# A change to a kernel

A Trainium2 kernel in raw Bass. Each change is traced through the code before it is run; then its result is given, and at the end why.

## The inputs

From the reference program:

~~~python
D_MODEL = 1024
BATCH = 1
SEQ = 256
DEPTH = 2
HEAD_DIM = 64
D_ATTN = D_MODEL // 2
N_Q_HEADS = D_ATTN // HEAD_DIM
N_KV_HEADS = 2
Q_PER_KV = N_Q_HEADS // N_KV_HEADS
D_KV = N_KV_HEADS * HEAD_DIM
D_FOURIER = D_MODEL - D_ATTN
N_FOURIER_GROUPS = 8
FOURIER_GROUP = D_FOURIER // N_FOURIER_GROUPS
D_IN = D_ATTN + 2 * D_KV + D_FOURIER
D_MIX = D_ATTN + D_FOURIER
WINDOW = 128
BLOCK = 128
ROPE_THETA = 500000.0
ROT_DIM = HEAD_DIM // 4
D_FF = 3584
N_EXPERTS = 8
TOP_K = 2
EPS = 1e-6
N_DENSE = (DEPTH + 1) // 2
N_MOE = DEPTH // 2
kernel_name = "hybrid_swa_fnet_moe_encoder"
_drawn_inputs = setup_inputs
def setup_inputs(seed: int = 0) -> dict:
    key = jax.random.key(seed)
    ks = jax.random.split(key, 20)
    f32 = jnp.float32
    def nrm(k, shape, scale):
        return jax.random.normal(k, shape, f32) * scale
    def gain(k, shape):
        return 1.0 + 0.1 * jax.random.normal(k, shape, f32)
    offsets = jax.random.randint(ks[1], (BATCH, 1), 0, 1024, dtype=jnp.int32)
    positions = jnp.arange(SEQ, dtype=jnp.int32)[None, :] + offsets
    return {
        "x": jax.random.normal(ks[0], (BATCH, SEQ, D_MODEL), f32),
        "positions": positions,
        "norm_mix": gain(ks[2], (DEPTH, D_MODEL)),
        "w_in": nrm(ks[3], (DEPTH, D_MODEL, D_IN), D_MODEL ** -0.5),
        "q_norm": gain(ks[4], (DEPTH, HEAD_DIM)),
        "k_norm": gain(ks[5], (DEPTH, HEAD_DIM)),
        "sink": nrm(ks[6], (DEPTH, N_Q_HEADS), 0.5),
        "w_fmix": nrm(ks[7], (DEPTH, N_FOURIER_GROUPS, FOURIER_GROUP, FOURIER_GROUP), FOURIER_GROUP ** -0.5),
        "g_attn_out": gain(ks[8], (DEPTH, D_ATTN)),
        "g_fourier_out": gain(ks[9], (DEPTH, D_FOURIER)),
        "w_out": nrm(ks[10], (DEPTH, D_MIX, D_MODEL), D_MIX ** -0.5),
        "norm_ffn": gain(ks[11], (DEPTH, D_MODEL)),
        "ffn_gate": nrm(ks[12], (N_DENSE, D_MODEL, D_FF), D_MODEL ** -0.5),
        "ffn_up": nrm(ks[13], (N_DENSE, D_MODEL, D_FF), D_MODEL ** -0.5),
        "ffn_down": nrm(ks[14], (N_DENSE, D_FF, D_MODEL), D_FF ** -0.5),
        "w_router": nrm(ks[15], (N_MOE, D_MODEL, N_EXPERTS), D_MODEL ** -0.5),
        "e_gate": nrm(ks[16], (N_MOE, N_EXPERTS, D_MODEL, D_FF), D_MODEL ** -0.5),
        "e_up": nrm(ks[17], (N_MOE, N_EXPERTS, D_MODEL, D_FF), D_MODEL ** -0.5),
        "e_down": nrm(ks[18], (N_MOE, N_EXPERTS, D_FF, D_MODEL), D_FF ** -0.5),
    }
def setup_inputs(seed=0):
    import zlib
    import numpy as np
    out = dict(_drawn_inputs(seed))
    spreads = {}
    factors = {'sink': 8.0}
    for name, (base, spread) in spreads.items():
        noise = np.random.default_rng([zlib.crc32(name.encode()), seed]).standard_normal(out[name].shape)
        drawn = base * np.exp(spread * noise) if base else spread * noise
        out[name] = __import__('jax').numpy.asarray(drawn.astype(out[name].dtype))
    for name, factor in factors.items():
        out[name] = (out[name] * factor).astype(out[name].dtype)
    return out
~~~

## The kernel

This version passes the check below. Parts that the changes do not touch are left out, as marked.

~~~python
from contextlib import ExitStack
import concourse.bass as bass
from concourse import mybir
F32 = mybir.dt.float32
F32R = mybir.dt.float32r
I32 = mybir.dt.int32
ALU = mybir.AluOpType
ACT = mybir.ActivationFunctionType
AX_X = mybir.AxisListType.X
P = 128
SEQ, D, DEPTH = 256, 1024, 2
TT = SEQ // P
KD = D // P
HEAD, NQ, NKV = 64, 8, 2
QPK = NQ // NKV
DQ, DKV = NQ * HEAD, NKV * HEAD
DA = DF = D // 2
NH = NQ + NKV
DIN = DQ + 2 * DKV + DF
V0, FO0 = DQ + DKV, DQ + 2 * DKV
HALF = 8
FF, NE = 3584, 8
JF = FF // 512
EPS = 1e-6
SCALE = HEAD ** -0.5
SLOTS = 2 * P
GW = 2048
RAW, SPL = 6, 3
MIXG = 9
JOBG = 6 * JF
C_ID = 0
C_MASK = C_ID + P
C_CS = C_MASK + TT * SEQ
C_CC = C_CS + TT * 2 * SEQ
C_SC = C_CC + P
C_U = C_SC + P
C_ONE = C_U + P
C_IOTA = C_ONE + P
C_LT = C_IOTA + P
C_FREQ = C_LT + NE * NE
C_JOB = C_FREQ + HALF
C_PIDX = C_JOB + NE
C_THR = C_PIDX + 1
C_N = C_THR + NE
TWO_PI = 6.283185307179586
# ... lines 46 to 48 left out
ROUND = 12582912.0
PI_SAFE = 3.1415925
def build_trunk(nc, x, positions, norm_mix, w_in, q_norm, k_norm, sink, w_fmix, g_attn_out,
                g_fourier_out, w_out, norm_ffn, ffn_gate, ffn_up, ffn_down, w_router,
                e_gate, e_up, e_down, consts, out):
    with ExitStack() as ctx:
        def sb(name, shape, dt=F32):
            return ctx.enter_context(nc.sbuf_tensor(name, shape, dt))
        def sem(name):
            return ctx.enter_context(nc.semaphore(name))
        raw = sb("raw", [P, RAW, GW])
        whi = sb("whi", [P, SPL, GW], F32R)
        wlo = sb("wlo", [P, SPL, GW], F32R)
        xs = sb("xs", [P, TT, D])
        hs = sb("hs", [P, TT, D])
        hThi = sb("hThi", [P, KD, SEQ], F32R)
        hTlo = sb("hTlo", [P, KD, SEQ], F32R)
# ... lines 66 to 72 left out
        gain1 = sb("gain1", [P, D])
        gain2 = sb("gain2", [P, D])
# ... lines 75 to 106 left out
        def cols(n, *dims):
            a = small[:, at[0]:at[0] + n]
            at[0] += n
            if len(dims) == 2:
                a = a.rearrange("p (a b) -> p a b", a=dims[0])
            if len(dims) == 3:
                a = a.rearrange("p (a b c) -> p a b c", a=dims[0], b=dims[1])
            return a
        eps = cols(1)
        warm = cols(1)
        ss = cols(TT)
        ssm = cols(2 * TT, TT, 2)
# ... lines 119 to 154 left out
        bank = [ctx.enter_context(nc.psum_tensor(f"bank{i}", [P, 512], F32)) for i in range(8)]
# ... lines 156 to 162 left out
        sq_s, sqd_s, std_s, h_s, hTp_s, hThi_s, hTlo_s = (sem("squares"), sem("squares_dve"), sem("std"), sem("h_ready"), sem("hT_in_psum"),
                                                   sem("hT_hi"), sem("hT_lo"))
# ... lines 165 to 178 left out
        def ffn_sems(tag):
            f = Ffn()
            f.silu, f.act = sem(tag + "silu"), sem(tag + "act_ready")
            f.T, f.hi, f.lo = sem(tag + "actT_in_psum"), sem(tag + "actT_hi"), sem(tag + "actT_lo")
            return f
# ... lines 184 to 198 left out
        def read_jobs(eng):
            eng.wait_ge(job_s, 1)
            return eng.value_load(jobtab[0:1, 3 * NE:3 * NE + 1], min_val=1, max_val=NE)
        def read_job(eng, n):
            return (eng.value_load(jobtab[0:1, bass.ds(n + NE, 1)], min_val=0, max_val=1),
                    eng.value_load(jobtab[0:1, bass.ds(n + 2 * NE, 1)], min_val=0, max_val=NE - 1))
# ... lines 205 to 207 left out
        moe_base = 2 * MIXG + JOBG
        assert moe_base % RAW == 0 and MIXG % SPL == 0 and JOBG % RAW == 0
        @block.sync
        def _(sp):
            sp.dma_start(xs[:, 0, :], x[0, 0:P, :]).then_inc(in_x, 16)
            sp.dma_start(xs[:, 1, :], x[0, P:SEQ, :]).then_inc(in_x, 16)
            sp.dma_start(cst[:, 0:P], consts[:, 0:P]).then_inc(in_id, 16)
            def slot_free(g):
                sp.wait_ge(lo_ready, g - RAW + 1)
            def put(slot, src):
                dst = raw[:, slot, :]
                if len(src.shape) == 3:
                    dst = dst.rearrange("p (k f) -> p k f", k=src.shape[1])
                sp.dma_start(dst, src).then_inc(landed[slot], 16)
            def mix(l):
                b = mix_base[l]
                wi = w_in[l].rearrange("(k p) n -> p k n", p=P)
                wo = w_out[l].rearrange("(k p) n -> p k n", p=P)
                srcs = [wi[:, 4 * h:4 * h + 4, 512 * c:512 * c + 512] for c in range(2) for h in range(2)]
                srcs += [wi[:, :, 1024:DIN]]
                srcs += [wo[:, 4 * h:4 * h + 4, 512 * c:512 * c + 512] for c in range(2) for h in range(2)]
                for i, s in enumerate(srcs):
                    if b + i >= RAW:
                        slot_free(b + i)
                    put((b + i) % RAW, s)
                    if b + i == 1:
                        sp.dma_start(cst[:, P:C_N], consts[:, P:C_N]).then_inc(in_c, 16)
            def ffn(part, base, slot0, wg, wu, wd):
                def up_gran(w, j, h):
                    return w[:, 4 * h:4 * h + 4, bass.ds(j * 512, 512)]
                def down_gran(j, h):
                    return wd[:, bass.ds(j * 4 + 2 * h, 2), :]
                if part == "start":
                    for i, s in enumerate([up_gran(wg, 0, 0), up_gran(wg, 0, 1), up_gran(wu, 0, 0), up_gran(wu, 0, 1)]):
                        slot_free(base + i)
                        put((slot0 + i) % RAW, s)
                    return
                with sp.Fori(0, JF - 1) as j:
                    for c in range(6):
                        slot_free(base + 4 + j * 6 + c)
                        s = [up_gran(wg, j + 1, 0), up_gran(wg, j + 1, 1), down_gran(j, 0), down_gran(j, 1),
                             up_gran(wu, j + 1, 0), up_gran(wu, j + 1, 1)][c]
                        put((slot0 + 4 + c) % RAW, s)
                for h in range(2):
                    slot_free(base + JOBG - 2 + h)
                    put((slot0 + JOBG - 2 + h) % RAW, down_gran(JF - 1, h))
            mix(0)
            for part in ("start", "rest"):
                ffn(part, dense_base, dense_base, ffn_gate[0].rearrange("(k p) n -> p k n", p=P),
                    ffn_up[0].rearrange("(k p) n -> p k n", p=P), ffn_down[0].rearrange("(k p) n -> p k n", p=P))
            mix(1)
            def job(part, n, e):
                w = [w_[0].rearrange("e (k p) n -> e p k n", p=P)[bass.ds(e, 1)].rearrange("e p k n -> (e p) k n")
                     for w_ in (e_gate, e_up, e_down)]
                ffn(part, n * JOBG + moe_base, moe_base, *w)
            def expert_of(n):
                return sp.value_load(jobtab[0:1, bass.ds(n, 1)], min_val=0, max_val=NE - 1)
            job("start", 0, 0)
            njobs = read_jobs(sp)
            with sp.Fori(0, njobs - 1) as n:
                job("rest", n, expert_of(n))
                job("start", n + 1, expert_of(n + 1))
            job("rest", njobs - 1, expert_of(njobs - 1))
            slot_free(njobs * JOBG + moe_base)
            put(moe_base % RAW, e_gate[0, 0].rearrange("(k p) n -> p k n", p=P)[:, 0:4, 0:512])
            for t in range(TT):
                sp.wait_ge(xadd_s, njobs * 4 + 2 * t + 2)
                sp.dma_start(out[0, t * P:(t + 1) * P, :], xs[:, t, :]).then_inc(out_s, 16)
            sp.wait_ge(out_s, 16 * TT)
        @block.gpsimd
        def _(pool):
            nc.gpsimd.memset(eps, EPS).then_inc(eps_set, 1)
            nc.gpsimd.memset(fmixW[:], 0.0).then_inc(fmix_zero, 1)
            for t in range(TT):
                pool.dma_start(posi[:, t:t + 1],
                               positions[0, t * P:(t + 1) * P].rearrange("(p o) -> p o", o=1)).then_inc(in_p, 16)
            pool.wait_ge(fmix_zero, 1)
            def mix_params(l):
                pool.dma_start(qkgain[:, 0:NQ, :], q_norm[l].partition_broadcast(P).unsqueeze(1)
                               .broadcast_to([P, NQ, HEAD])).then_inc(in_mix, 16)
                pool.dma_start(qkgain[:, NQ:NH, :], k_norm[l].partition_broadcast(P).unsqueeze(1)
                               .broadcast_to([P, NKV, HEAD])).then_inc(in_mix, 16)
                pool.dma_start(sinks[:], sink[l].partition_broadcast(P)).then_inc(in_mix, 16)
                for a in range(2):
                    pool.dma_start(fmixW[64 * a:64 * a + 64, :, 64 * a:64 * a + 64],
                                   w_fmix[l].rearrange("(c two) i o -> two i c o", two=2)[a]).then_inc(in_mix, 16)
            def gain(g):
                pool.dma_start(gain1[:], g.partition_broadcast(P)).then_inc(in_gain, 16)
            def gains2(l):
                pool.dma_start(gain2[:, 0:DA], g_attn_out[l].partition_broadcast(P)).then_inc(in_gain2, 16)
                pool.dma_start(gain2[:, DA:D], g_fourier_out[l].partition_broadcast(P)).then_inc(in_gain2, 16)
            mix_params(0)
            gains2(0)
            pool.wait_ge(h_s, TT)
            gain(norm_ffn[0])
            pool.wait_ge(h_s, 2 * TT)
            mix_params(1)
            gains2(1)
            pool.wait_ge(h_s, 3 * TT)
            gain(norm_mix[1])
            pool.wait_ge(h_s, 4 * TT)
            gain(norm_ffn[1])
            pool.wait_ge(w_used, MIXG + JOBG)
            for v in (actThi, actTlo):
                nc.gpsimd.memset(v[:].bitcast(F32), 0.0).then_inc(wrz_s, 1)
            pool.wait_ge(mstd_s, 2)
            pool.dma_start(wr, w_router[0].rearrange("(k p) e -> p k e", p=P)).then_inc(in_wr, 16)
        x_need = {0: 0, 2: 4, 3: 8, 5: 12}
        @block.tensor
        def _(pe):
            def mm(o, a, b, start, stop):
                return nc.tensor.matmul(o, a, b, start=start, stop=stop)
            def mm3(o, ahi, alo, bhi, blo, start, stop):
                mm(o, ahi, bhi, start, False)
                mm(o, ahi, blo, False, False)
                return mm(o, alo, bhi, False, stop)
            def block_of(slot, b, width=512):
                return whi[:, slot, b * width:(b + 1) * width], wlo[:, slot, b * width:(b + 1) * width]
            def norm_T(u):
                if u:
                    pe.wait_ge(hTlo_s, 4 * u)
                else:
                    pe.wait_ge(in_id, 16)
                for t in range(TT):
                    pe.wait_ge(h_s, u * TT + t + 1)
                    for k in range(KD):
                        m = nc.tensor.transpose(bank[k // 2][:, (k % 2) * SEQ + t * P:(k % 2) * SEQ + (t + 1) * P],
                                                hs[:, t, k * P:(k + 1) * P], ident)
                        if t == TT - 1 and k % 2:
                            m.then_inc(hTp_s, 1)
            def hT_split(u, k):
                if k % 2 == 0:
                    pe.wait_ge(hTlo_s, 4 * u + k // 2 + 1)
            def project(g, banks, first, last, u=None):
                pe.wait_ge(lo_ready, g + 1)
                for t in range(TT):
                    for b in range(4):
                        k = (0 if first else 4) + b
                        if u is not None and t == 0:
                            hT_split(u, k)
                        whb, wlb = block_of(g % SPL, b)
                        tok = slice(t * P, (t + 1) * P)
                        m = mm3(bank[banks[t]][:], hThi[:, k, tok], hTlo[:, k, tok], whb, wlb,
                                first and b == 0, last and b == 3)
                m.then_inc(w_used, 1)
            def mix(l):
# ... lines 354 to 361 left out
                for t in range(TT):
                    for k in range(KD):
                        whb, wlb = block_of(g % SPL, k, 256)
                        tok = slice(t * P, (t + 1) * P)
                        m = mm3(bank[t][:, 0:256], hThi[:, k, tok], hTlo[:, k, tok], whb, wlb, k == 0, k == KD - 1)
                m.then_inc(w_used, 1)
# ... lines 368 to 432 left out
            def gate_up(tiles, lhi, llo, g, slot, half, to_bank, tokens=None):
                pe.wait_ge(lo_ready, g + 1)
                for t in range(tiles):
                    for b in range(4):
                        whb, wlb = block_of(slot, b)
                        if tokens and t == 0:
                            tokens(4 * half + b)
                        m = mm3(bank[to_bank + t][:], lhi(4 * half + b, t), llo(4 * half + b, t), whb, wlb,
                                half == 0 and b == 0, half == 1 and b == 3)
                m.then_inc(w_used, 1)
            def act_T(f, tiles, step):
                for t in range(tiles):
                    pe.wait_ge(f.act, step * 2 + (t + 1) * (2 // tiles))
                    for b in range(4):
                        m = nc.tensor.transpose(bank[2 + t][:, b * P:(b + 1) * P], actg[:, t, b * P:(b + 1) * P], ident)
                    m.then_inc(f.T, 2 // tiles)
            def down(f, tiles, step, g, slot, half, first, last):
# ... lines 450 to 460 left out
                m.then_inc(w_used, 1)
            def swiglu(f, tiles, lhi, llo, base, slot0, n7, after_gate0=None, before_last=None, y_free=None,
                       tokens=None):
                def s(i):
                    return (slot0 + i) % SPL
                pe_gate = lambda g, i, half: gate_up(tiles, lhi, llo, g, s(i), half, 0)
                pe_up = lambda g, i, half: gate_up(tiles, lhi, llo, g, s(i), half, 2)
                for half in range(2):
                    gate_up(tiles, lhi, llo, base + half, s(half), half, 0, tokens)
                if after_gate0:
                    after_gate0()
                pe_up(base + 2, 2, 0)
                pe_up(base + 3, 3, 1)
                def body(j, first):
                    b = base + 4 + j * 6
                    pe.wait_ge(f.silu, (n7 + j + 1) * 2)
                    pe_gate(b, 4, 0)
                    act_T(f, tiles, n7 + j)
                    pe_gate(b + 1, 5, 1)
                    down(f, tiles, n7 + j, b + 2, s(6), 0, first, False)
                    down(f, tiles, n7 + j, b + 3, s(7), 1, False, False)
                    pe_up(b + 4, 8, 0)
                    pe_up(b + 5, 9, 1)
                if y_free:
                    y_free()
                body(0, True)
                with pe.Fori(1, JF - 1) as j:
                    body(j, False)
                if before_last:
                    before_last(0)
                act_T(f, tiles, n7 + JF - 1)
                if before_last:
                    before_last(1)
                down(f, tiles, n7 + JF - 1, base + JOBG - 2, s(JOBG - 2), 0, False, False)
                down(f, tiles, n7 + JF - 1, base + JOBG - 1, s(JOBG - 1), 1, False, True)
            def dense():
                norm_T(2)
                tok = lambda t: slice(t * P, (t + 1) * P)
                swiglu(dn, TT, lambda k, t: hThi[:, k, tok(t)], lambda k, t: hTlo[:, k, tok(t)],
                       dense_base, dense_base, 0, y_free=lambda: pe.wait_ge(x_s, 4),
                       tokens=lambda k: hT_split(2, k))
            def gather(half, sel, done):
                for k in range(4 * half, 4 * half + 4):
                    for t in range(TT):
                        m = mm(bank[half][:, (k % 4) * P:(k % 4 + 1) * P], hs[:, t, k * P:(k + 1) * P],
                               sel[:, t, :], t == 0, t == TT - 1)
                m.then_inc(done, 1)
            def scatter(sel, y, b0, done):
                for t in range(TT):
                    for c in range(2):
                        mm(bank[b0 + 2 * t + c][:], sel[:, t * P:(t + 1) * P], y[:, c * 512:(c + 1) * 512],
                           True, True).then_inc(done, 1)
            def router():
                norm_T(5)
                pe.wait_ge(wrl_s, 1)
                for k in range(KD):
                    hT_split(5, k)
                    for i, (a, b) in enumerate([(0, 0), (0, 1), (1, 0), (1, 1)]):
                        w = (actThi, actTlo)[a][:].rearrange("p t b s -> p (t b) s")[:, k, :]
                        m = mm(bank[4][:, 0:SEQ], w, (hThi, hTlo)[b][:, k, :], k == 0 and i == 0, k == KD - 1 and i == 3)
                m.then_inc(lg_s, 1)
                pe.wait_ge(lgc_s, 1)
                for t in range(TT):
                    m = nc.tensor.transpose(bank[5][:, t * NE:(t + 1) * NE], lgT[:, t * P:(t + 1) * P], ident[0:NE, 0:NE])
                m.then_inc(lt_s, 1)
                pe.wait_ge(d_s, 1)
                o = lambda i: bank[6][:, i * NE:(i + 1) * NE]
                mm(o(0), upper, both[:, 0, :], True, True)
                mm(o(1), upper, both[:, 1, :], True, False)
                mm(o(1), ones, both[:, 0, :], False, True)
                mm(o(2), ones, both[:, 0, :], True, False)
                mm(o(2), ones, both[:, 1, :], False, True).then_inc(cnt_s, 1)
                pe.wait_ge(sel_s, 1)
                for half in range(2):
                    gather(half, selG, gth_s)
                pe.wait_ge(diag_s, 8)
                for i in range(2):
                    mm(bank[2 + i][:], ones, diag[:, 4 * i:4 * i + 4, :], True, True).then_inc(row_s, 1)
# ... lines 539 to 543 left out
            with pe.Fori(0, njobs) as n:
                two, before = read_job(pe, n)
                def scatter_last():
                    pe.wait_ge(yc_s, n * 2 + 2)
                    pe.wait_ge(gst_s, n + 1)
                    scatter(selS, ysb, 4, sca_s)
                def gather_next(half):
                    if half == 0:
                        pe.wait_ge(sel_s, n + 2)
                        pe.wait_ge(mo.silu, (n + 1) * 2 * JF)
                    gather(half, selG, gth_s)
                def job_split(k):
                    if k % 4 == 0:
                        pe.wait_ge(xlo_s, n * 2 + k // 4 + 1)
                def job(tiles):
                    swiglu(mo, tiles, lambda k, t: xThi[:, t, k, :], lambda k, t: xTlo[:, t, k, :],
                           n * JOBG + moe_base, moe_base, n * JF, after_gate0=scatter_last,
                           before_last=gather_next, y_free=lambda: pe.wait_ge(xadd_s, n * 4 + 4),
                           tokens=job_split)
                with pe.If(two == 1):
# ... lines 564 to 575 left out
                with pe.Else():
                    job(1)
            pe.wait_ge(yc_s, njobs * 2 + 2)
            pe.wait_ge(gst_s, njobs + 1)
            scatter(selS, ysb, 4, sca_s)
        @block.scalar
        def _(act):
            act.dma_start(gain1[:], norm_mix[0].partition_broadcast(P)).then_inc(in_gain0, 16)
            def split_hi(g, off, lap):
                act.wait_ge(landed[off % RAW], (lap + 1) * 16)
                if not isinstance(g, int) or g >= SPL:
                    act.wait_ge(w_used, g - SPL + 1)
                nc.scalar.activation(whi[:, off % SPL, :], raw[:, off % RAW, :], ACT.Copy).then_inc(hi_ready, 1)
            def his(*gs):
                for g in gs:
                    split_hi(g, g, g // RAW)
            def warm_sqrt():
                nc.scalar.activation(warm, eps, ACT.Sqrt)
            def norm_stats(u):
                v = {0: 1, 2: 2, 3: 3, 5: 4}[u]
                if u == 0:
                    act.wait_ge(eps_set, 1)
                    warm_sqrt()
                    act.wait_ge(in_x, 32)
                else:
                    warm_sqrt()
                    act.wait_ge(hTp_s, 4 * u)
                    act.wait_ge(x_s, x_need[u] - 1)
                nc.scalar.activation(hs[:, 0, :], xs[:, 0, :], ACT.Square, accum_out=ss[:, 0:1]).then_inc(sq_s, 1)
                act.wait_ge(sq_s, v)
                act.wait_ge(sqd_s, v)
                nc.scalar.activation(ss, ss, ACT.Sqrt, bias=eps, scale=1.0 / D).then_inc(std_s, 1)
            def hT_hi(u):
                for b in range(4):
                    act.wait_ge(hTp_s, 4 * u + b + 1)
                    nc.scalar.activation(hThi[:, 2 * b:2 * b + 2, :].rearrange("p k s -> p (k s)"), bank[b][:],
                                         ACT.Copy).then_inc(hThi_s, 1)
            def copy(o, i, s):
                return nc.scalar.activation(o, i, ACT.Copy).then_inc(s, 1)
            def mix(l):
# ... lines 616 to 633 left out
                q = qss.rearrange("p a b -> p (a b)")
                nc.scalar.activation(q, q, ACT.Sqrt, bias=eps, scale=1.0 / HEAD).then_inc(qstd_s, 1)
                if l == 0:
                    act.wait_ge(trig_in, 2)
# ... lines 638 to 678 left out
                sm = ssm.rearrange("p a b -> p (a b)")
                nc.scalar.activation(sm, sm, ACT.Sqrt, bias=eps, scale=1.0 / DA).then_inc(mstd_s, 1)
                hT_hi(3 * l + 1)
                his(b + 8)
            def actT_hi(f, tiles, step):
                for t in range(tiles):
                    act.wait_ge(f.T, step * 2 + (t + 1) * (2 // tiles))
                    nc.scalar.activation(actThi[:, t].rearrange("p b s -> p (b s)"), bank[2 + t][:],
                                         ACT.Copy).then_inc(f.hi, 2 // tiles)
            def swiglu(f, tiles, base, off0, lap0, n7, start=None, before_last=None, done=0):
                def sp_(i, extra=0):
                    split_hi(base + i + extra * 6, off0 + i, lap0 + (off0 % RAW + i) // RAW + extra)
                def silu(granules):
                    act.wait_ge(w_used, granules)
                    for t in range(tiles):
                        nc.scalar.activation(actg[:, t, :], bank[t][:], ACT.Silu).then_inc(f.silu, 2 // tiles)
                for i in range(done, 2):
                    sp_(i)
                if start:
                    start()
                sp_(2)
                silu(base + 2)
                sp_(3)
                sp_(4)
                sp_(5)
                with act.Fori(0, JF - 1) as j:
                    sp_(6, j)
                    actT_hi(f, tiles, n7 + j)
                    sp_(7, j)
                    silu(base + j * 6 + 6)
                    sp_(8, j)
                    sp_(9, j)
                    sp_(10, j)
                    sp_(11, j)
                if before_last:
                    sp_(JOBG - 12, 2)
                    before_last(0)
                actT_hi(f, tiles, n7 + JF - 1)
                if before_last:
                    before_last(1)
            mix(0)
            norm_stats(2)
            his(dense_base)
            hT_hi(2)
            swiglu(dn, TT, dense_base, dense_base, dense_base // RAW, 0, done=1)
            mix(1)
            act.wait_ge(in_wr, 16)
            act.wait_ge(wrz_s, 2)
            nc.scalar.activation(actThi[:].rearrange("p t b s -> p (t b) s")[:, :, 0:NE], wr, ACT.Copy).then_inc(wrc_s, 1)
            norm_stats(5)
            hT_hi(5)
            his(moe_base)
            act.wait_ge(lg_s, 1)
            copy(lgT, bank[4][0:NE, 0:SEQ], lgc_s)
            act.wait_ge(d_s, 1)
            nc.scalar.activation(e2, e1, ACT.Exp).then_inc(e_s, 1)
            def x_hi(n, half, tile=0, gathered=gth_s, done=xhi_s):
                act.wait_ge(gathered, n * 2 + half + 1)
                nc.scalar.activation(xThi[:, tile, 4 * half:4 * half + 4, :].rearrange("p k s -> p (k s)"),
                                     bank[half][:], ACT.Copy).then_inc(done, 1)
            def y_copy(y, b0, done):
                for c in range(2):
                    copy(y[:, c * 512:(c + 1) * 512], bank[b0 + c][:], done)
            for half in range(2):
                x_hi(0, half)
            for i in range(2):
                act.wait_ge(row_s, i + 1)
                copy(rows[:, 2 * i:2 * i + 2, :].rearrange("p a b -> p (a b)"), bank[2 + i][:], rowc_s)
            njobs = read_jobs(act)
            act.wait_ge(yz_s, 2)
            with act.Fori(0, njobs) as n:
                two, before = read_job(act, n)
                def y_last():
                    act.wait_ge(w_used, n * JOBG + moe_base)
                    y_copy(ysb, 4, yc_s)
                def job(tiles):
                    swiglu(mo, tiles, n * JOBG + moe_base, moe_base, n * (JOBG // RAW) + moe_base // RAW, n * JF,
                           start=y_last, before_last=lambda half: x_hi(n + 1, half), done=1)
                with act.If(two == 1):
                    for half in range(2):
                        x_hi(before, half, 1, gth2_s, xhi2_s)
                    job(2)
                    act.wait_ge(w_used, n * JOBG + moe_base + JOBG)
                    y_copy(ysb2, 6, yc2_s)
                with act.Else():
                    job(1)
            act.wait_ge(w_used, njobs * JOBG + moe_base)
            y_copy(ysb, 4, yc_s)
        @block.vector
        def _(dve):
            steps = [0]
            base_v = [None]
            def link(ins):
                steps[0] += 1
                ins.then_inc(link_s, 1)
                dve.wait_ge(link_s, steps[0] if base_v[0] is None else base_v[0] + steps[0])
            def tt(o, a, b, op):
                return nc.vector.tensor_tensor(o, a, b, op)
            def split_lo(g, off):
                dve.wait_ge(hi_ready, g + 1)
                tt(wlo[:, off % SPL, :], raw[:, off % RAW, :], whi[:, off % SPL, :].bitcast(F32),
                   ALU.subtract).then_inc(lo_ready, 1)
            def los(*gs):
                for g in gs:
                    split_lo(g, g)
            def hT_lo(u):
                for b in range(4):
                    dve.wait_ge(hThi_s, 4 * u + b + 1)
                    tt(hTlo[:, 2 * b:2 * b + 2, :].rearrange("p k s -> p (k s)"), bank[b][:],
                       hThi[:, 2 * b:2 * b + 2, :].rearrange("p k s -> p (k s)").bitcast(F32),
                       ALU.subtract).then_inc(hTlo_s, 1)
            def norm(u):
                v = {0: 1, 2: 2, 3: 3, 5: 4}[u]
                if u == 0:
                    dve.wait_ge(in_x, 32)
                else:
                    dve.wait_ge(hTp_s, 4 * u)
                    dve.wait_ge(x_s, x_need[u])
                nc.vector.tensor_tensor_reduce(out=hs[:, 1, :], in0=xs[:, 1, :], in1=xs[:, 1, :], scale=1.0, scalar=0.0,
                                               op0=ALU.mult, op1=ALU.add, accum_out=ss[:, 1:2]).then_inc(sqd_s, 1)
                dve.wait_ge(std_s, v)
                link(nc.vector.reciprocal(ss, ss))
                if u == 0:
                    dve.wait_ge(in_gain0, 16)
                else:
                    dve.wait_ge(in_gain, 16 * (v - 1))
                for t in range(TT):
                    nc.vector.scalar_tensor_tensor(out=hs[:, t, :], in0=xs[:, t, :], scalar=ss[:, t:t + 1],
                                                   in1=gain1[:], op0=ALU.mult, op1=ALU.mult).then_inc(h_s, 1)
            def add_x(b, t, c, s_done):
                xa = xs[:, t, c * 512:(c + 1) * 512]
                tt(xa, bank[b][:], xa, ALU.add).then_inc(s_done, 1)
            def trig():
                dve.wait_ge(in_p, 16 * TT)
                dve.wait_ge(in_c, 16)
                link(nc.vector.tensor_copy(posf, posi[:]))
                fr = cst[:, C_FREQ:C_FREQ + HALF]
                for t in range(TT):
                    m = nc.vector.tensor_scalar(ang[:, t, :], fr, posf[:, t:t + 1], None, ALU.mult)
                link(m)
                a, a2 = (v.rearrange("p a b -> p (a b)") for v in (ang, ang2))
                link(nc.vector.tensor_scalar(a2, a, 1.0 / TWO_PI, ROUND, ALU.mult, ALU.add))
                link(nc.vector.tensor_scalar(a2, a2, ROUND, None, ALU.subtract))
                for part in (PI_1, PI_2, PI_3):
                    link(nc.vector.scalar_tensor_tensor(out=a, in0=a2, scalar=-part, in1=a, op0=ALU.mult, op1=ALU.add))
                link(nc.vector.tensor_scalar(a, a, PI_SAFE, -PI_SAFE, ALU.min, ALU.max))
                link(nc.vector.scalar_tensor_tensor(out=a2, in0=a, scalar=-1.0, in1=a, op0=ALU.mult, op1=ALU.max))
                nc.vector.tensor_scalar(a2, a2, -1.0, TWO_PI / 4, ALU.mult, ALU.add).then_inc(trig_in, 2)
            def qk_norm(l):
                dve.wait_ge(zc_s, 6 * l + 4)
                zqk = zs[:, :, 0:NH * HEAD]
                link(tt(qks, zqk, zqk, ALU.mult))
                nc.vector.tensor_reduce(qss, qks.rearrange("p t (h d) -> p t h d", h=NH), AX_X,
                                        ALU.add).then_inc(qss_s, 1)
                dve.wait_ge(qstd_s, l + 1)
                link(nc.vector.reciprocal(qss, qss))
                for t in range(TT):
                    z3 = zs[:, t, 0:NH * HEAD].rearrange("p (h d) -> p h d", h=NH)
                    m = tt(z3, z3, qss[:, t].unsqueeze(2).broadcast_to([P, NH, HEAD]), ALU.mult)
                link(m)
                dve.wait_ge(in_mix, 80 * (l + 1))
                for t in range(TT):
                    tt(qks[:, t, 0:DQ].rearrange("p (i g d) -> p g i d", i=QPK, g=NKV),
                       zs[:, t, 0:DQ].rearrange("p (g i d) -> p g i d", g=NKV, i=QPK),
                       qkgain[:, 0:NQ, :].rearrange("p (g i) d -> p g i d", g=NKV), ALU.mult)
                    m = tt(qks[:, t, DQ:V0].rearrange("p (h d) -> p h d", h=NKV),
                           zs[:, t, DQ:V0].rearrange("p (h d) -> p h d", h=NKV), qkgain[:, NQ:NH, :], ALU.mult)
# ... lines 846 to 857 left out
            def softmax(l, r):
                for i in range(QPK):
                    dve.wait_ge(sc_s, 8 * l + 4 * r + i + 1)
                    m = tt(probs[:, r, i].rearrange("p t s -> p (t s)"), bank[4 * (1 - r) + i][:], mask,
                           ALU.add).then_inc(scm_s, 1)
                dve.wait_ge(scm_s, 8 * l + 4 * r + 4)
                m3, n3 = mx[:, r], negm[:, r]
                link(nc.vector.tensor_reduce(m3, probs[:, r], AX_X, ALU.max))
                sk = sinks[:, QPK * r:QPK * (r + 1)].unsqueeze(2).broadcast_to([P, QPK, TT])
                link(nc.vector.scalar_tensor_tensor(out=m3, in0=m3, scalar=SCALE, in1=sk, op0=ALU.mult, op1=ALU.max))
                nc.vector.tensor_tensor(esink[:, r], sk, m3, ALU.subtract)
                nc.vector.tensor_scalar(n3, m3, -1.0, None, ALU.mult).then_inc(mx_s, 1)
            def probsT_dve(l, r):
                for i in range(2, 4):
                    dve.wait_ge(pT_s, 4 * (2 * l + r) + i + 1)
                    if r == 1:
                        dve.wait_ge(o_s, 4 * l + 2)
                    nc.vector.tensor_copy(probsT[:, i].rearrange("p a b c -> p (a b c)"),
                                          bank[4 + i][:]).then_inc(pTd_s, 1)
            def attn_out(l, r):
                dve.wait_ge(e_s, 2 * l + r + 1)
                rs, es = (v[:, r].rearrange("p a b -> p (a b)") for v in (rsum, esink))
                link(tt(rs, rs, es, ALU.add))
                link(nc.vector.reciprocal(rs, rs))
                for t in range(TT):
                    dve.wait_ge(o_s, 4 * l + 2 * r + t + 1)
                    tt(hs[:, t, r * 256:(r + 1) * 256].rearrange("p (h d) -> p h d", h=QPK),
                       bank[2 * r + t][:].rearrange("p (h g d) -> p h g d", h=QPK, g=NKV)[:, :, r, :],
                       rsum[:, r, :, t].unsqueeze(2).broadcast_to([P, QPK, HEAD]), ALU.mult).then_inc(a_s, 1)
            def mix(l):
                b = mix_base[l]
                norm(3 * l)
                los(b)
                hT_lo(3 * l)
                if l == 0:
                    trig()
                los(b + 1, b + 2, b + 3, b + 4)
                qk_norm(l)
                los(b + 5)
                softmax(l, 0)
                softmax(l, 1)
                probsT_dve(l, 0)
                los(b + 6)
                attn_out(l, 0)
                probsT_dve(l, 1)
                attn_out(l, 1)
                los(b + 7)
                dve.wait_ge(mstd_s, l + 1)
                link(nc.vector.reciprocal(ssm, ssm))
                dve.wait_ge(in_gain2, 32 * (l + 1))
                for t in range(TT):
                    for c in range(2):
                        hc = hs[:, t, c * 512:(c + 1) * 512]
                        m = nc.vector.scalar_tensor_tensor(out=hc, in0=hc, scalar=ssm[:, t, c:c + 1],
                                                           in1=gain2[:, c * 512:(c + 1) * 512], op0=ALU.mult, op1=ALU.mult)
                    m.then_inc(h_s, 1)
                hT_lo(3 * l + 1)
                los(b + 8)
                if l == 1:
                    router_split()
                for c in range(2):
                    dve.wait_ge(w_used, b + 7 + 2 * c)
                    for t in range(TT):
                        add_x(4 + 2 * c + t, t, c, x_s)
            def act_mul(f, tiles, step, granules):
                dve.wait_ge(w_used, granules)
                for t in range(tiles):
                    dve.wait_ge(f.silu, step * 2 + (t + 1) * (2 // tiles))
                    tt(actg[:, t, :], bank[2 + t][:], actg[:, t, :], ALU.mult).then_inc(f.act, 2 // tiles)
            def actT_lo(f, tiles, step):
                for t in range(tiles):
                    dve.wait_ge(f.hi, step * 2 + (t + 1) * (2 // tiles))
                    tt(actTlo[:, t].rearrange("p b s -> p (b s)"), bank[2 + t][:],
                       actThi[:, t].rearrange("p b s -> p (b s)").bitcast(F32), ALU.subtract).then_inc(f.lo, 2 // tiles)
            def swiglu(f, tiles, base, off0, n7, start=None, middle=None, before_last=None, done=0):
                def sp_(i, extra=0):
                    split_lo(base + i + extra * 6, off0 + i)
                def chunk(j, middle=(None, None)):
                    act_mul(f, tiles, n7 + j, base + j * 6 + 4)
                    sp_(6, j)
                    actT_lo(f, tiles, n7 + j)
                    sp_(7, j)
                    sp_(8, j)
                    if middle[0]:
                        middle[0]()
                    sp_(9, j)
                    sp_(10, j)
                    if middle[1]:
                        middle[1]()
                    sp_(11, j)
                for i in range(done, 3):
                    sp_(i)
                if start:
                    start()
                sp_(3)
                sp_(4)
                sp_(5)
                if middle:
                    chunk(0, middle)
                with dve.Fori(1 if middle else 0, JF - 1) as j:
                    chunk(j)
                act_mul(f, tiles, n7 + JF - 1, base + JOBG - 2)
                if before_last:
                    sp_(JOBG - 6, 1)
                    before_last(0)
                actT_lo(f, tiles, n7 + JF - 1)
                if before_last:
                    before_last(1)
            def router_split():
                a3 = lambda v: v.rearrange("p t b s -> p (t b) s")
                dve.wait_ge(wrc_s, 1)
                tt(a3(actTlo[:])[:, :, 0:NE], wr, a3(actThi[:])[:, :, 0:NE].bitcast(F32), ALU.subtract).then_inc(wrl_s, 1)
            def router():
                los(moe_base)
                dve.wait_ge(lt_s, 1)
                link(nc.vector.tensor_copy(lg.rearrange("p a b -> p (a b)"), bank[5][:, 0:TT * NE]))
                full = [P, TT, NE, NE]
                other, own = lg.unsqueeze(2).broadcast_to(full), lg.unsqueeze(3).broadcast_to(full)
                for t in range(TT):
                    tt(cmp1[:, t], other[:, t], own[:, t], ALU.is_gt)
                    m = tt(cmp2[:, t], other[:, t], own[:, t], ALU.is_equal)
                link(m)
                for t in range(TT):
                    m = tt(cmp2[:, t], cmp2[:, t], ltri, ALU.mult)
                link(m)
                link(tt(cmp1, cmp1, cmp2, ALU.add))
                link(nc.vector.tensor_reduce(rank, cmp1, AX_X, ALU.add))
                for c in range(2):
                    m = nc.vector.tensor_scalar(pick[:, c], rank, float(c), None, ALU.is_equal)
                link(m)
                for c in range(2):
                    tt(pickv[:, c], pick[:, c], lg, ALU.mult)
                link(tt(both, pick[:, 0], pick[:, 1], ALU.add))
                link(nc.vector.tensor_reduce(lc, pickv, AX_X, ALU.add))
# ... lines 992 to 994 left out
                link(nc.vector.reciprocal(gate[:, 0], e1))
                tt(gate[:, 1], gate[:, 0], e2, ALU.mult)
                nc.vector.memset(selS, 0.0).then_inc(gst_s, 1)
                nc.vector.tensor_copy(sidx, cst[:, C_PIDX:C_PIDX + 1])
# ... lines 999 to 1004 left out
                link(nc.vector.tensor_scalar(big, posc[:, 2], float(P), None, ALU.is_gt))
                link(tt(cmp1[:, 0], jobs.unsqueeze(1).broadcast_to([P, NE, NE]), ltri, ALU.mult))
                link(nc.vector.tensor_reduce(jbase, cmp1[:, 0], AX_X, ALU.add))
                link(tt(jend, jbase, jobs, ALU.add))
# ... lines 1009 to 1017 left out
                for q, v in enumerate((gslot, gate)):
                    for c in range(2):
                        for t in range(TT):
                            nc.vector.tensor_scalar(diag[:, 4 * q + 2 * c + t, :], ident, v[:, c, t:t + 1], None,
                                                    ALU.mult).then_inc(diag_s, 1)
                full8 = [P, NE, NE]
                je, jb, jc = (pflat[:, 1024 + 64 * i:1088 + 64 * i].rearrange("p (j e) -> p j e", j=NE) for i in range(3))
# ... lines 1025 to 1034 left out
                nc.vector.tensor_copy(jobtab[:], jexp[0:1, :]).then_inc(job_s, 1)
            def select_tokens(to, tmp, io, done, step):
                for t in range(TT):
                    m = nc.vector.tensor_scalar(tmp[:, t * P:(t + 1) * P], io, gslot[:, 0, t:t + 1], None, ALU.is_equal)
                step(m)
                for t in range(TT):
                    m = nc.vector.scalar_tensor_tensor(out=to[:, t, :], in0=io, scalar=gslot[:, 1, t:t + 1],
                                                       in1=tmp[:, t * P:(t + 1) * P], op0=ALU.is_equal, op1=ALU.add)
                m.then_inc(done, 1)
            def select_slots(to, tmp, idx, done, step):
                for c in range(2):
                    m = nc.vector.scalar_tensor_tensor(out=(tmp, to)[c], in0=rows[:, c, :], scalar=idx,
                                                       in1=rows[:, 2 + c, :], op0=ALU.is_equal, op1=ALU.mult)
                step(m)
                tt(to, to, tmp, ALU.add).then_inc(done, 1)
            def x_lo(n, half, tile=0, split=xhi_s, done=xlo_s):
                dve.wait_ge(split, n * 2 + half + 1)
                cut = lambda v: v[:, tile, 4 * half:4 * half + 4, :].rearrange("p k s -> p (k s)")
                tt(cut(xTlo), bank[half][:], cut(xThi).bitcast(F32), ALU.subtract).then_inc(done, 1)
            mix(0)
            norm(2)
# ... lines 1056 to 1058 left out
            for t in range(TT):
                if t == 0:
                    dve.wait_ge(y0_s, 1)
                else:
                    dve.wait_ge(w_used, dense_base + JOBG)
                for c in range(2):
                    add_x(4 + 2 * t + c, t, c, x_s)
# ... lines 1066 to 1069 left out
            for half in range(2):
                x_lo(0, half)
            dve.wait_ge(rowc_s, 2)
            njobs = read_jobs(dve)
            start_steps = steps[0]
            STEPS, STEPS2 = 3, 3
            with dve.Fori(0, njobs) as n:
# ... lines 1077 to 1079 left out
                def link2(ins):
                    step2[0] += 1
                    ins.then_inc(link2_s, 1)
                    dve.wait_ge(link2_s, before * STEPS2 + step2[0])
                def scattered():
                    for t in range(TT):
                        for c in range(2):
                            dve.wait_ge(sca_s, n * 4 + 2 * t + c + 1)
                            add_x(4 + 2 * t + c, t, c, xadd_s)
                def way_back():
                    select_slots(selS, tmpS, sidx, gst_s, link)
                def next_way_in():
                    nc.vector.tensor_scalar(sidx, sidx, float(SLOTS), None, ALU.add)
                    link(nc.vector.tensor_scalar(iota, iota, float(SLOTS), None, ALU.add))
                    select_tokens(selG, tmpS, iota, sel_s, link)
                def job(tiles):
                    steps[0] = start_steps
                    swiglu(mo, tiles, n * JOBG + moe_base, moe_base, n * JF, start=scattered,
                           middle=(way_back, next_way_in), before_last=lambda half: x_lo(n + 1, half), done=1)
                    assert steps[0] == start_steps + STEPS
                with dve.If(two == 1):
                    nc.vector.tensor_scalar(sidx2, sidx, float(P), None, ALU.add)
                    link2(nc.vector.tensor_scalar(iota2, iota, float(P), None, ALU.add))
                    select_tokens(selG2, tmpS2, iota2, sel2_s, link2)
                    for half in range(2):
                        x_lo(before, half, 1, xhi2_s, xlo2_s)
                    job(2)
                    select_slots(selS2, tmpS2, sidx2, gst2_s, link2)
                    assert step2[0] == STEPS2
                    for t in range(TT):
                        for c in range(2):
                            dve.wait_ge(sca2_s, before * 4 + 2 * t + c + 1)
                            add_x(2 * t + c, t, c, xadd2_s)
                with dve.Else():
                    job(1)
            for t in range(TT):
                for c in range(2):
                    dve.wait_ge(sca_s, njobs * 4 + 2 * t + c + 1)
                    add_x(4 + 2 * t + c, t, c, xadd_s)
def constants():
# ... lines 1120 to 1130 left out
    for i in range(2):
        r = slice(HEAD * i, HEAD * (i + 1))
        c[r, C_CC + HEAD * i:C_CC + HEAD * (i + 1)] = np.cos(b) * norm
        c[r, C_SC + HEAD * i:C_SC + HEAD * (i + 1)] = -np.sin(b) * norm
# ... lines 1135 to 1144 left out
_INS = ['x', 'positions', 'norm_mix', 'w_in', 'q_norm', 'k_norm', 'sink', 'w_fmix', 'g_attn_out',
        'g_fourier_out', 'w_out', 'norm_ffn', 'ffn_gate', 'ffn_up', 'ffn_down', 'w_router',
        'e_gate', 'e_up', 'e_down']
def kernel(**inputs):
# ... lines 1149 to 1153 left out
    for name, a in [(n, inputs[n]) for n in _INS] + [("consts", constants())]:
        a = _np.ascontiguousarray(a)
        arrays[f"in_{name}_dram"] = a
        args.append(nc.dram_tensor(f"in_{name}_dram", a.shape, mybir.dt.from_np(a.dtype), kind="ExternalInput").ap())
    args.append(nc.dram_tensor("out_0_dram", (1, SEQ, D), F32, kind="ExternalOutput").ap())
# ... lines 1159 to 1162 left out
~~~

## The check

Each version is built for the chip and then run in the instruction-level simulator with its race detector on. The run must end, and the outputs must be finite and agree with the reference within bounds. A version can fail by a data race, a semaphore race, a deadlock, NaN or inf, wrong values, a read of memory that it has not written, or a refusal by the build. The simulator fills memory that was never written with NaN and refuses most reads of bytes that still belong to an earlier tile.

## Change 1, to the kernel above

~~~diff
--- before.py
+++ after.py
@@ -25,6 +25,7 @@
 SCALE = HEAD ** -0.5
 SLOTS = 2 * P
 GW = 2048
+AHEAD = 2
 RAW, SPL = 6, 3
 MIXG = 9
 JOBG = 6 * JF
@@ -268,8 +269,9 @@
                 job("rest", n, expert_of(n))
                 job("start", n + 1, expert_of(n + 1))
             job("rest", njobs - 1, expert_of(njobs - 1))
-            slot_free(njobs * JOBG + moe_base)
-            put(moe_base % RAW, e_gate[0, 0].rearrange("(k p) n -> p k n", p=P)[:, 0:4, 0:512])
+            for i in range(AHEAD):
+                slot_free(njobs * JOBG + moe_base + i)
+                put((moe_base + i) % RAW, e_gate[0, 0].rearrange("(k p) n -> p k n", p=P)[:, 0:4, 0:512])
             for t in range(TT):
                 sp.wait_ge(xadd_s, njobs * 4 + 2 * t + 2)
                 sp.dma_start(out[0, t * P:(t + 1) * P, :], xs[:, t, :]).then_inc(out_s, 16)
@@ -298,14 +300,14 @@
                 pool.dma_start(gain2[:, DA:D], g_fourier_out[l].partition_broadcast(P)).then_inc(in_gain2, 16)
             mix_params(0)
             gains2(0)
-            pool.wait_ge(h_s, TT)
+            pool.wait_ge(h_s, 2 * TT)
             gain(norm_ffn[0])
-            pool.wait_ge(h_s, 2 * TT)
+            pool.wait_ge(h_s, 4 * TT)
             mix_params(1)
             gains2(1)
-            pool.wait_ge(h_s, 3 * TT)
+            pool.wait_ge(h_s, 6 * TT)
             gain(norm_mix[1])
-            pool.wait_ge(h_s, 4 * TT)
+            pool.wait_ge(h_s, 8 * TT)
             gain(norm_ffn[1])
             pool.wait_ge(w_used, MIXG + JOBG)
             for v in (actThi, actTlo):
@@ -329,8 +331,9 @@
                 else:
                     pe.wait_ge(in_id, 16)
                 for t in range(TT):
-                    pe.wait_ge(h_s, u * TT + t + 1)
                     for k in range(KD):
+                        if k % 4 == 0:
+                            pe.wait_ge(h_s, 2 * (u * TT + t) + k // 4 + 1)
                         m = nc.tensor.transpose(bank[k // 2][:, (k % 2) * SEQ + t * P:(k % 2) * SEQ + (t + 1) * P],
                                                 hs[:, t, k * P:(k + 1) * P], ident)
                         if t == TT - 1 and k % 2:
@@ -716,6 +719,7 @@
                 actT_hi(f, tiles, n7 + JF - 1)
                 if before_last:
                     before_last(1)
+                    sp_(JOBG - 11, 2)
             mix(0)
             norm_stats(2)
             his(dense_base)
@@ -727,7 +731,7 @@
             nc.scalar.activation(actThi[:].rearrange("p t b s -> p (t b) s")[:, :, 0:NE], wr, ACT.Copy).then_inc(wrc_s, 1)
             norm_stats(5)
             hT_hi(5)
-            his(moe_base)
+            his(moe_base, moe_base + 1)
             act.wait_ge(lg_s, 1)
             copy(lgT, bank[4][0:NE, 0:SEQ], lgc_s)
             act.wait_ge(d_s, 1)
@@ -748,12 +752,13 @@
             act.wait_ge(yz_s, 2)
             with act.Fori(0, njobs) as n:
                 two, before = read_job(act, n)
+                nc.scalar.activation(warm, eps, ACT.Silu)
                 def y_last():
                     act.wait_ge(w_used, n * JOBG + moe_base)
                     y_copy(ysb, 4, yc_s)
                 def job(tiles):
                     swiglu(mo, tiles, n * JOBG + moe_base, moe_base, n * (JOBG // RAW) + moe_base // RAW, n * JF,
-                           start=y_last, before_last=lambda half: x_hi(n + 1, half), done=1)
+                           start=y_last, before_last=lambda half: x_hi(n + 1, half), done=AHEAD)
                 with act.If(two == 1):
                     for half in range(2):
                         x_hi(before, half, 1, gth2_s, xhi2_s)
@@ -803,8 +808,10 @@
                 else:
                     dve.wait_ge(in_gain, 16 * (v - 1))
                 for t in range(TT):
-                    nc.vector.scalar_tensor_tensor(out=hs[:, t, :], in0=xs[:, t, :], scalar=ss[:, t:t + 1],
-                                                   in1=gain1[:], op0=ALU.mult, op1=ALU.mult).then_inc(h_s, 1)
+                    for c in range(2):
+                        cut = slice(c * 512, (c + 1) * 512)
+                        nc.vector.scalar_tensor_tensor(out=hs[:, t, cut], in0=xs[:, t, cut], scalar=ss[:, t:t + 1],
+                                                       in1=gain1[:, cut], op0=ALU.mult, op1=ALU.mult).then_inc(h_s, 1)
             def add_x(b, t, c, s_done):
                 xa = xs[:, t, c * 512:(c + 1) * 512]
                 tt(xa, bank[b][:], xa, ALU.add).then_inc(s_done, 1)
@@ -908,9 +915,9 @@
                 for t in range(TT):
                     for c in range(2):
                         hc = hs[:, t, c * 512:(c + 1) * 512]
-                        m = nc.vector.scalar_tensor_tensor(out=hc, in0=hc, scalar=ssm[:, t, c:c + 1],
-                                                           in1=gain2[:, c * 512:(c + 1) * 512], op0=ALU.mult, op1=ALU.mult)
-                    m.then_inc(h_s, 1)
+                        nc.vector.scalar_tensor_tensor(out=hc, in0=hc, scalar=ssm[:, t, c:c + 1],
+                                                       in1=gain2[:, c * 512:(c + 1) * 512],
+                                                       op0=ALU.mult, op1=ALU.mult).then_inc(h_s, 1)
                 hT_lo(3 * l + 1)
                 los(b + 8)
                 if l == 1:
@@ -963,12 +970,13 @@
                 actT_lo(f, tiles, n7 + JF - 1)
                 if before_last:
                     before_last(1)
+                    sp_(JOBG - 5, 1)
             def router_split():
                 a3 = lambda v: v.rearrange("p t b s -> p (t b) s")
                 dve.wait_ge(wrc_s, 1)
                 tt(a3(actTlo[:])[:, :, 0:NE], wr, a3(actThi[:])[:, :, 0:NE].bitcast(F32), ALU.subtract).then_inc(wrl_s, 1)
             def router():
-                los(moe_base)
+                los(moe_base, moe_base + 1)
                 dve.wait_ge(lt_s, 1)
                 link(nc.vector.tensor_copy(lg.rearrange("p a b -> p (a b)"), bank[5][:, 0:TT * NE]))
                 full = [P, TT, NE, NE]
@@ -1095,7 +1103,7 @@
                 def job(tiles):
                     steps[0] = start_steps
                     swiglu(mo, tiles, n * JOBG + moe_base, moe_base, n * JF, start=scattered,
-                           middle=(way_back, next_way_in), before_last=lambda half: x_lo(n + 1, half), done=1)
+                           middle=(way_back, next_way_in), before_last=lambda half: x_lo(n + 1, half), done=AHEAD)
                     assert steps[0] == start_steps + STEPS
                 with dve.If(two == 1):
                     nc.vector.tensor_scalar(sidx2, sidx, float(P), None, ALU.add)
~~~

### Trace

1. Hunks in order.
- Constants: `AHEAD = 2`.
- Sync tail: one closing put becomes two, into raw slots 0 and 1, using `landed[0]`, `landed[1]` and `lo_ready`.
- Pool: thresholds on `h_s` become 2, 4, 6 and 8 times TT.
- PE `norm_T`: the `h_s` wait moves inside the k loop, at k = 0 and 4; banks 0-3 and `hs`.
- Scalar `swiglu`: adds `sp_(JOBG - 11, 2)`; `whi`, `landed`, `w_used`, `hi_ready`.
- Scalar preamble: `his(moe_base, moe_base + 1)`.
- Scalar loop: adds a Silu from `eps` to `warm`; `done=AHEAD`.
- Vector `norm`: two 512-column writes per token tile, each incrementing `h_s`.
- Vector `mix`: `h_s` per half.
- Vector `swiglu`: adds `sp_(JOBG - 5, 1)`; router splits two granules; `done=AHEAD`.

2. `h_s` count. Each norm event now gives 2 tiles x 2 halves = 4 increments, in `norm` and in `mix` alike. PE asks for `2 * (u * TT + t) + k // 4 + 1`. For u=0 that is 1, 2, 3, 4; for u=2 it is 9 to 12; for u=5 it is 21 to 24. Six events total 24, so the last wait is met exactly. All increments come from VectorE, whose queue is FIFO.

3. Does each wait cover the bytes transposed? The wait at k=0 covers chunks 0-3, columns 0-511, which is `cut` for c=0. The wait at k=4 covers columns 512-1023. In `mix`, `hc` uses the same cut. The c=1 write touches no column that PE reads after the c=0 wait. Closed.

4. PE may now start half a tile earlier. Could banks 0-3 still have a reader? `pe.wait_ge(hTlo_s, 4 * u)` remains, so the previous hT reads are over. In `mix` the first increment still follows `dve.wait_ge(mstd_s, l + 1)` and the linked reciprocal, as the former first increment did. In `norm` for u>0 it follows `x_s` and `std_s`. No new bank reader falls between half and whole tile, since the second half reads only SBUF.

5. `hs` overwrites. ScalarE writes squares into `hs[:, 0, :]`, and VectorE waits for `std_s` before both halves. VectorE's own squares in `hs[:, 1, :]` finished before `sqd_s`, which ScalarE awaited before `std_s`. The next norm waits on `hTp_s`, still raised four times per u at t=1, odd k. Closed.

6. Pool thresholds. `gain1` is replaced by `norm_ffn[0]` at 4, after all four u=0 reads. `mix_params(1)` and `gains2(1)` go at 8, after u=1. `norm_mix[1]` goes at 12, after u=2, and `norm_ffn[1]` at 16, after u=3. VectorE waits `16 * (v - 1)`, giving 16, 32 and 48 for the three gains. Values match. Any further `h_s` wait in left-out lines of mix or router cannot be examined.

7. Granule arithmetic. `moe_base` = 18 + 42 = 60. In job n with base B, ScalarE's loop ends with `sp_(11, 5)`, granule B+41. Then `sp_(30, 2)` is B+42, and `sp_(31, 2)` is B+43. Its offset is 91: raw slot 91 % 6 = 1, split slot 91 % 3 = 1. For B=60 the granule is 103, with the same residues 1 and 1. The lap is lap0 + 31 // 6 + 2 = lap0 + 7, and JOBG // RAW = 7. That is the next job's granule 1. VectorE's `sp_(37, 1)` is B+43, offset 97, residues 1 and 1. Both engines agree.

8. Is a granule split twice or skipped? ScalarE `range(2, 2)` is empty, so the next job begins with `start()` then `sp_(2)`. VectorE `range(2, 3)` begins with granule 2. The first job gets 60 and 61 from `his` and `los`. The dense call keeps `done=1` and has no `before_last`, so the new line does not run there. Order on both engines stays consecutive, so `hi_ready` and `lo_ready` still identify granules.

9. First job: granule 61 waits `landed[1]` at (61 // 6 + 1) * 16 = 176 and `w_used` >= 59. Sync puts 60-63 in `job("start", 0, 0)`, before reading the job table, so the data does not depend on the router. Granule 58 is layer 1's b+7, consumed in the output projection before the x additions that `norm_stats(5)` awaits. No cycle there.

10. Could the end-of-job split deadlock? ScalarE at B+43 waits `w_used` >= B+41, so PE must finish `down` of B+40. PE's order is gather 0, `act_T`, gather 1, then that `down`. Lines of `down` are partly left out; its operands are the actT splits and granule B+40. ScalarE has issued `actT_hi` and `x_hi` half 1 before the new split. VectorE runs `actT_lo` and `x_lo` half 1 before its own new split, so neither upstream piece waits on B+43. PE does not need B+43 until the next job. Closed.

11. Does overwriting split slot 1 race with PE? Its former tenant is B+40, and `w_used` >= B+41 proves that one consumed. VectorE writes `wlo` only after `hi_ready` B+44, so it inherits that order. Attaching the increment to the last matmul is sound because the Trainium skill states that TensorE matmuls complete in program order.

12. Who fills raw slot 1? For a middle job, `job("start", n + 1, ...)` puts B+43. For the last job the new loop puts it after `lo_ready` >= B+38, meaning B+37, the slot's former tenant, has been split. That split is within the ordinary chunks, so the put is reachable. The `landed[1]` count then reaches (lap0 + 8) * 16. Both closing loads are consumed, and sync proceeds to the `xadd_s` waits. Without the second put the last job would stall; it is present.

13. The two-tile branch: after the job, ScalarE waits `w_used` >= B+42 and copies `ysb2`; VectorE selects slots. Both follow B+43, which only needed B+40 consumed. PE's wrapper in the branch is left out, but its needed `ysb2` copy remains reachable.

14. The Silu: `eps` was awaited through `eps_set` in `norm_stats(0)`, and `warm` is a one-column ScalarE scratch with no printed reader. Operands are fp32 SBUF columns, legal for ScalarE. Between repeated writes ScalarE passes waits that follow from its own later increments, such as `sq_s` in `norm_stats` and `w_used` inside each job. It touches no semaphore. VectorE's link steps are untouched, so `STEPS` still equals 3.

15. Whether slot 1 of the weight buffers is aliased as router scratch lies in left-out allocation lines; nothing printed suggests it. The riskiest new access is the early rewrite of split slot 1 with B+43. It is closed by `act.wait_ge(w_used, g - SPL + 1)`, with `landed[off % RAW]` fed by the second closing put. The counts meet and no cycle appears, so the forecast is that the version passes.

Verdict before the run: it passes the check (chance of passing: 87 in 100).

### Result

The version passed the check.

## Why change 1 passed

A near version deadlocked:

~~~text
DeadlockException: Deadlock detected!
simulate(): machine quiescent with 53 timeline(s) still parked — deadlock:
  core 0 I-3231: parked on SemWait { wait: SyncWait { sync_type: semaphore, id: 125, ant_name: Some("hT_in_psum"), wait_mode: sem_ge_imm, wait_value: Some(9), wait_reg: None }, receive_overhead_ns: 8 }
  core 0 I-4033: parked on SemWait { wait: SyncWait { sync_type: semaphore, id: 105, ant_name: Some("gain1_loaded"), wait_mode: sem_ge_imm, wait_value: Some(16), wait_reg: None }, receive_overhead_ns: 7 }
[cut]
~~~

From that version to this one:

~~~diff
--- before.py
+++ after.py
@@ -301,7 +301,7 @@
             mix_params(0)
             gains2(0)
-            pool.wait_ge(h_s, 8 * TT)
+            pool.wait_ge(h_s, 2 * TT)
             gain(norm_ffn[0])
-            pool.wait_ge(h_s, 8 * TT)
+            pool.wait_ge(h_s, 4 * TT)
             mix_params(1)
             gains2(1)
~~~

The tightest place is the Pool queue's thresholds on `h_s`. The change makes every norm event give 4 increments instead of 2, so the four Pool waits on `h_s` were doubled to mark the same points as before. Too low a value lets `gain(norm_ffn[0])` rewrite `gain1` while event 0 still reads it. Too high a value makes a cycle.

`pool.wait_ge(h_s, 2 * TT)` asks for 4: all of event 0's writes, which events 0 and 1 (total 8) exceed before event 2 needs the gain.

The near version asks for `8 * TT`, 16, there. Events 0 and 1 stop at 8. `norm(2)` in VectorE needs `dve.wait_ge(in_gain, 16 * (v - 1))` with v = 2, so 16, and that is the parked wait on `gain1_loaded` (likely `in_gain`). Pool issues that load only at `h_s` 16, and the missing increments, 9 to 16, come only after that wait, in `norm(2)` itself and in `norm(3)`. The wait of 9 on `hT_in_psum` matches `hT_hi(2)`: 4 * 2 + 0 + 1. It likely waits on PE, whose first transpose for event 2 needs `h_s` 9.

The rule, from the code: a wait placed before a load must be reachable without any increment that needs the load. The message shows the two parked waits; that Pool closes the cycle is read from the code.

The trace in hindsight. The forecast was right. Step 6 decided it: it sets the Pool thresholds 4, 8, 12 and 16 against the gain waits 16, 32 and 48, and the recount agrees, as do step 2's 9 to 12 and 21 to 24. Steps 7 to 12 also recount: residues 1 and 1, lap0 + 7, 176, `w_used` 59, B+41 and B+38. Step 15 named the early rewrite of split slot 1 as the riskiest access, whereas the near version broke on step 6's thresholds.

Steps 4, 6, 10, 13 and 15 touched left-out lines. The pass settles, for the simulator, the doubts about unseen `h_s` waits, `down` and aliasing; nothing was run on a chip.

To carry over. When a change makes a producer increment a semaphore more often, recount every waiter on every queue, and check each threshold from both sides: late enough to cover the last read, early enough not to need work that depends on what follows the wait.
